# A change to a kernel

A Trainium2 kernel in raw Bass. Each change is traced through the code before it is run; then its result is given, and at the end why.

## The inputs

From the reference program:

~~~python
D_MODEL = 1024
BATCH = 1
SEQ = 512
DEPTH = 1
N_HEADS_A = 8
HEAD_DIM = 64
WIDTH_A = N_HEADS_A * HEAD_DIM
IDX_HEADS = 8
IDX_DIM = 64
TOPK_MAX = 256
N_HEADS_B = 8
WIDTH_B = N_HEADS_B * HEAD_DIM
N_BUCKETS = 32
MAX_DISTANCE = 128
PEER_HEADS = 8
N_KEYS = 128
N_EXPERTS = N_KEYS * N_KEYS
PEER_QDIM = 256
PEER_HALF = PEER_QDIM // 2
PEER_TOPK = 16
Q_BLOCK = 128
TOK_CHUNK = 128
EPS = 1e-6
IN_SPLIT_SIZES = (WIDTH_A, WIDTH_A, WIDTH_A,
                  IDX_HEADS * IDX_DIM, IDX_DIM, IDX_HEADS,
                  WIDTH_B, WIDTH_B, WIDTH_B,
                  D_MODEL, D_MODEL)
IN_WIDTH = 3 * WIDTH_A + IDX_HEADS * IDX_DIM + IDX_DIM + IDX_HEADS + 3 * WIDTH_B + 2 * D_MODEL
CHUNK = 64
N_META = 16
D_MIX = D_MODEL
D_ATTN = D_MIX // 2
N_HEADS = D_ATTN // HEAD_DIM
D_POOL = D_MIX - D_ATTN
POOL_WINDOWS = (2, 4, 8, 16)
N_POOL_GROUPS = len(POOL_WINDOWS)
POOL_GROUP_DIM = D_POOL // N_POOL_GROUPS
D_IN = 3 * D_ATTN + N_HEADS + D_POOL
def setup_inputs(seed=0):
    out = dict(first_inputs(seed))
    for name, value in second_inputs(seed + 1).items():
        if name != "x":
            out[name + "_2"] = value
    return out
def setup_inputs(seed=0):
    import zlib
    import numpy as np
    out = dict(_drawn_inputs(seed))
    spreads = {}
    factors = {'b_ada': 5.187,
     'norm1_g': 4.415,
     'norm2_g': 3.623,
     'rel_bias': 3.854,
     'q_norm_w_2': 6.209,
     'k_norm_w_2': 8.0}
    for name, (base, spread) in spreads.items():
        noise = np.random.default_rng([zlib.crc32(name.encode()), seed]).standard_normal(out[name].shape)
        drawn = base * np.exp(spread * noise) if base else spread * noise
        out[name] = __import__('jax').numpy.asarray(drawn.astype(out[name].dtype))
    for name, factor in factors.items():
        out[name] = (out[name] * factor).astype(out[name].dtype)
    return out
~~~

## The kernel

This version passes the check below. Parts that the changes do not touch are left out, as marked.

~~~python
import concourse.bass as bass
from concourse import mybir
from contextlib import ExitStack, contextmanager
P = 128
D = 1024
KT = D // P
T = 512
TT = T // P
META = 16
L2 = META + T
NH, DH = 8, 64
HP = NH // 2
TOPK = 128
BUCKETS = 32
REL = T + P - 1
PH, NK, PK = 8, 128, 16
ADA = 6 * D // P
FF = 2816 // P
EPS = 1e-6
GATED, TAKEN = -1e30, -3e38
SLOTS = 4
HIGHS = 2
SLOT = 8
HEADS = TT * PH
FIRST, EARLY = 2, 4
PARTS, BEST_PART = 12, 7
IDX_SCALE = 64 ** -0.5 * 8 ** -0.5
B_ADA, G1, G2, GF, N1, N2, QN, PS, BF = 0, 48, 56, 64, 72, 80, 88, 90, 94
B_FG = 96
SMALL = B_FG + KT * NH
S_QK, S_KI, S_WI, S_V, S_GATE = 0, 20, 21, 22, 30
S_PROJ, S_OUT, S_WQ = 46, 54, 62
FIRST_BLOCK = 78
B_IN, B_V, B_POOL, B_OUT, B_UP, B_DOWN, BLOCK = 0, 12, 16, 17, 25, 69, 93
TILES = FIRST_BLOCK + BLOCK
RING_TILES = FIRST_BLOCK + 2 * BLOCK
V_QK, V_KI, V_WI, V_PROJ, V_OUT = 0, 20, 21, 22, 30
A_V, A_GATE, A_WQ = 0, 4, 20
SQ0, MS = [0, 8], [0, 1]
# ... lines 40 to 48 stand in the diff
    for n in range(HEADS * PK):
        if todo and (n // PK >= EARLY or n % PK < PARTS):
            at[n].append(todo.pop(0))
# ... lines 52 to 59 stand in the diff
    table, count, sums = {}, [0] * 8, [0] * 8
    for g in range(2):
        turn = 0
        def claim(name, *banks):
            table[(g, *name)] = [(b, count[b], sums[b]) for b in banks]
            for b in banks:
                count[b] += 1
                sums[b] += name[0] not in BY_TILE and name[0] != "y"
        def next_bank(*name):
            nonlocal turn
            claim(name, ROTATE[g][turn % len(ROTATE[g])])
            turn += 1
        next_bank("final")
        next_bank("norm")
        for m in range(12):
            next_bank("in", m)
            if 3 <= m < 11:
                next_bank("square", m - 3)
        next_bank("forget")
        for b in range(3 - g):
            next_bank("v", b)
        for b in range(2):
            next_bank("pool", b)
        for u in range(16):
            i = 2 * g + u % 2
            if g == 0:
                claim(("scores", u), 1)
                claim(("turned", u), 2)
            else:
                claim(("scores", u), 2 * (u % 2), *([2 * (u % 2) + 1] if i == 3 else []))
                claim(("turned", u), 4 + u % 2)
                if i == 3:
                    claim(("turned_meta", u), 6)
            if u % 4 == 0:
                claim(("y", u // 4), 3 if g == 0 else 7)
# ... lines 95 to 109 stand in the diff
    def until(self, t):
        assert t >= self.t, (t, self.t)
        while self.t < t:
            self.t += 1
            yield
class Signal:
    CREDIT = 4
    def __init__(self, sem):
        self.sem = sem
    def ready(self, n):
        return n + 1 + self.CREDIT
    def free(self, n, depth):
        return n + 1 + self.CREDIT - depth
class Steps:
    def __init__(self, eng, sem):
        self.eng, self.sem, self.n, self.shift = eng, sem, 0, 0
    def __call__(self, instruction):
        instruction.then_inc(self.sem, 1)
        self.n += 1
    def wait(self):
        self.eng.wait_ge(self.sem, self.shift + self.n)
    @contextmanager
    def loop(self, count, per):
        with self.eng.Fori(0, count) as i:
            base, shift = self.n, self.shift
            self.shift = shift + i * per
            yield i
            assert self.n - base == per, (self.n - base, per)
        self.n, self.shift = base + per * count, shift
def program(nc, xT, metaT, cond, w_ada, small, onehot, rel_bias, w_stream, sub_keys, experts, outT):
    f32, u32, f32r = mybir.dt.float32, mybir.dt.uint32, mybir.dt.float32r
    ALU, ACT, AX = mybir.AluOpType, mybir.ActivationFunctionType, mybir.AxisListType.X
    rel_dram = nc.dram_tensor("rel_rows", (NH, REL + 1), f32, kind="Internal").ap()
    ctx = ExitStack()
    with ctx:
        def sb(name, shape, dtype=f32):
            return ctx.enter_context(nc.sbuf_tensor(name, shape, dtype))
        place = {}
        def sb_placed(name, shape, dtype=f32):
            place[name] = -(-nc.sbuf_base // 32) * 32
            return sb(name, shape, dtype)
        def over(name, shape, other, dtype=f32r, start=0):
            return nc.alloc_sbuf_tensor_at(name, shape, dtype, offset=place[other] + 4 * start)
        def sem(name):
            return ctx.enter_context(nc.semaphore(name))
        x = sb("x", [P, KT, L2])
        hn = sb_placed("hn", [P, KT, L2])
# ... lines 157 to 207 left out
        probT = [take(TT, P) for _ in range(2)]
        stage = [take(T) for _ in range(2)]
# ... lines 210 to 227 left out
        az = [[take(T - P * i) for i in range(TT)] for _ in range(2)]
# ... lines 229 to 247 left out
        qh = [take(T) for _ in range(2)]
# ... lines 249 to 274 left out
        mix = nc.alloc_sbuf_tensor_at("mix", [P, KT, PAIR], f32, offset=place["hn"] + 4 * KT * WIDE[0])
# ... lines 276 to 300 left out
        silu = inside(tail_of_hn, 6 * PAIR, 2, PAIR)
        outb = silu
        act_ff = ([inside(w_rest, f * PAIR, PAIR) for f in range(8)] + [mix[:, f, :] for f in range(8)]
                  + [inside(tail_of_hn, f * PAIR, PAIR) for f in range(6)])
# ... lines 305 to 308 left out
        bank_free = [sem(f"bank_free{b}") for b in range(8)]
        def claimed(g, *name):
            return CLAIMS[(g, *name)]
        def wait_full(eng, g, *name):
            if name[0] in BY_TILE:
                first, each = BY_TILE[name[0]]
                eng.wait_ge(tile_done.sem, tile_done.ready(FIRST_BLOCK + g * BLOCK + first + each * name[1]))
            elif name[0] == "y":
                eng.wait_ge(values_done.sem, values_done.ready(16 * g + 4 * name[1] + 3))
            else:
                for b, _, n in claimed(g, *name):
                    eng.wait_ge(bank_full[b], n + 1)
            return bank_of(g, *name)
        def bank_of(g, *name):
            return CLAIMS[(g, *name)][0][0]
# ... lines 324 to 339 left out
        tile_done = signal("pe", "tile_done")
# ... lines 341 to 391 left out
        f_taken = signal("dve", "f_taken")
# ... lines 393 to 396 left out
        squared = signal("act", "squared")
# ... lines 398 to 428 left out
        def _(sp_eng):
# ... lines 430 to 434 left out
            def refill(q, j):
                eng.wait_ge(tile_done.sem, tile_done.ready(q * SLOTS + j))
                eng.dma_start(ring[:, j, :], w_stream[(q + 1) * SLOTS + j]).then_inc(ring_ready[j], 16)
            def store(g, m):
                eng.wait_ge(o_ready.sem, o_ready.ready(g * KT + m))
                eng.dma_start(outT[m * P:(m + 1) * P, g * PAIR:(g + 1) * PAIR], outb[:, m % 2, :])\
# ... lines 441 to 463 left out
            with eng.Fori(4, FIRST_BLOCK // SLOTS - 1) as q:
                for j in range(SLOTS):
                    refill(q, j)
            for n in range(FIRST_BLOCK // SLOTS * SLOTS, RING_TILES):
                g, t = divmod(n - FIRST_BLOCK, BLOCK)
                late = n - (FIRST_BLOCK + B_DOWN + 7)
                if late >= 0 and late % 3 == 0 and late < 3 * KT:
                    store(0, late // 3)
                eng.wait_ge(tile_done.sem, tile_done.ready(n - SLOTS))
                eng.dma_start(ring[:, n % SLOTS, :], w_stream[n if n < FIRST_BLOCK else FIRST_BLOCK + t])\
# ... lines 474 to 479 left out
        def _(pe):
# ... lines 481 to 487 left out
            def part(a, *index):
                return tuple(half[index] for half in a)
# ... lines 490 to 510 left out
            def tile_pair(t0, high):
                pe.wait_ge(w_split.sem, w_split.ready(t0 + 1))
                low = ring_low[:, t0 % SLOTS:t0 % SLOTS + 2, :]
                return tuple(a.rearrange("p c (k m) -> p k c m", m=P) for a in (high[:], low))
            def pair_by_token(b, w):
                for i in range(TT):
                    last = by_token(bank(b + i // 2, 2 * P, i % 2 * 2 * P), w, slice(META + i * P, META + (i + 1) * P))
                last.then_inc(tile_done.sem, 2)
# ... lines 519 to 528 left out
            with pe.Fori(0, 5) as q:
                for j in range(4):
                    w = tile(S_QK, j, q, 4)
                    pe.wait_ge(dense_dve.sem, dense_dve.free(q * 4 + j, 2))
                    dense(bank(j % 2), w, rhs, 0 if j == 0 else None).then_inc(tile_done.sem, 1)
            w = tile(S_KI, 0)
            pe.wait_ge(dense_dve.sem, dense_dve.free(V_KI, 2))
            dense(bank(0), w, rhs).then_inc(tile_done.sem, 1)
# ... lines 537 to 541 left out
            last.then_inc(tile_done.sem, 1)
# ... lines 543 to 560 left out
            with pe.Fori(0, HP) as q:
# ... lines 562 to 585 left out
                for u in range(U + 2):
                    if u + 1 < U:
                        scores(u + 1)
                    if u % 2 == 1 and u < U:
                        w = tile(S_GATE, u // 2, q, 4)
                        pe.wait_ge(dense_act.sem, dense_act.free(A_GATE + q * 4 + u // 2, 2))
                        dense(bank(u // 2 % 2), w, rhs).then_inc(tile_done.sem, 1)
# ... lines 593 to 640 left out
            with pe.Fori(0, 2) as q:
                for j in range(4):
# ... lines 643 to 648 left out
                    last.then_inc(tile_done.sem, 1)
            pe.wait_ge(dense_dve.sem, dense_dve.ready(V_OUT - 1))
            with pe.Fori(0, 2) as q:
                for j in range(4):
                    w = tile(S_OUT, j, q, 4)
                    pe.wait_ge(dense_dve.sem, dense_dve.free(V_OUT + q * 4 + j, 2))
                    dense(bank(j % 2), w, (merged_high, merged_low)).then_inc(tile_done.sem, 1)
            norm(1)
            pe.wait_ge(keys_loaded, 16)
            def query(j, q=0, per=0):
                w = tile(S_WQ, j, q, per)
                pe.wait_ge(dense_act.sem, dense_act.free(A_WQ + q * per + j, 2))
                dense(bank(j % 2), w, rhs, 1 if j == 0 else None).then_inc(tile_done.sem, 1)
            def key_scores(j, q=0, per=0):
                pe.wait_ge(dense_act.sem, dense_act.ready(A_WQ + q * per + j))
                pe.wait_ge(key_taken.sem, key_taken.free(q * per + j, 2))
                for i in range(TT):
                    last = mm(bank(2 + j % 2, P, i * P), qh[j % 2][:, i * P:(i + 1) * P],
                              keys[:, q * per + j, :], start=True, stop=True)
                last.then_inc(key_done.sem, 1)
            def token_rows(n):
                tokens = slice(META + n * P, META + (n + 1) * P)
                pe.wait_ge(htok_taken.sem, htok_taken.free(n, 1))
                if n:
                    pe.wait_ge(key_taken.sem, key_taken.ready(15))
                for k in range(KT):
                    out = bank(6 if n == 0 else 2, P, k * P)
                    mm(out, hn_high[:, k, tokens], ident_r[:], start=True, stop=False)
                    last = mm(out, hn_low[:, k, tokens], ident_r[:], start=False, stop=True)
                last.then_inc(htok_done.sem, 1)
            query(0)
            for j in range(7):
                query(j + 1)
                key_scores(j)
                if j == 1:
                    token_rows(0)
            key_scores(7)
            def combine(n):
                j, c = n // P, n % P
                if c == 0:
                    pe.wait_ge(acc_done.sem, acc_done.free(j, 1))
                pe.wait_ge(diag_done.sem, diag_done.ready(n + 1))
                for a in range(2):
                    for odd in range(2):
                        s = (n + odd) % SLOT
                        for t in range(2):
                            k = slice(HALF * t, HALF * t + HALF)
                            b = t ^ odd
                            last = mm(bank(4 + 2 * odd + a)[HALF * b:HALF * b + HALF, :], diag[k, s, :],
                                      rows[k, s, D + a * 512:D + (a + 1) * 512], start=c == 0, stop=c == P - 2)
                        if a == 1:
                            last.then_inc(rows_used.sem, 1)
            def turn(j, part_of):
                if part_of == 0:
                    pe.wait_ge(acc_done.sem, acc_done.ready(j))
# ... lines 704 to 711 stand in the diff
                    mm(bank(0, P, c * P), acc[:, 0, own_k], ident[:], start=True, stop=False)
                    last = mm(bank(0, P, c * P), acc[:, 1, own_k], turned, start=False, stop=True)
                last.then_inc(f_done.sem, 1)
            def block2(g):
                ticks = Ticks()
                lo, wide = LO[g], WIDE[g]
                meta = wide - PAIR
                ring_at = FIRST_BLOCK + g * BLOCK
                def taken(*name):
                    for b, seq, _ in claimed(g, *name):
                        if seq:
                            pe.wait_ge(bank_free[b], seq)
                    return bank_of(g, *name)
                def weights(t):
                    n = ring_at + t
                    pe.wait_ge(ring_ready[n % SLOTS], 16 * (n // SLOTS + 1))
                    return ring[:, n % SLOTS, :]
                def stationary(t):
                    return weights(t).rearrange("p (k m) -> p k m", m=P)
                def mean_square(k, name, width, source):
                    b = bank_of(g, name)
                    pe.wait_ge(squared.sem, squared.ready((3 * g + source) * KT + k))
                    last = mm(bank(b, width), mean_ones[:], n_t[:, k, 0:width], start=k == 0, stop=k == KT - 1)
                    if k == KT - 1:
                        last.then_inc(bank_full[b], 1)
                for t in range(2):
                    yield from ticks.until(4 + t)
                    if t == 0:
                        taken("final")
                    for k in range(4 * t, 4 * t + 4):
                        mean_square(k, "final", PAIR, 0)
                for t in range(2):
                    yield from ticks.until(14 + t)
                    if t == 0:
                        taken("norm")
                    for k in range(4 * t, 4 * t + 4):
                        mean_square(k, "norm", wide, 1)
                for m in range(12):
                    yield from ticks.until(T_IN + 2 * m)
                    w = stationary(B_IN + m)
                    b = taken("in", m)
                    for k in range(KT):
                        if k == 4:
                            yield from ticks.until(T_IN + 2 * m + 1)
                        if k == 4 and 3 <= m < 11:
                            c = taken("square", m - 3)
# ... lines 758 to 763 left out
                    last.then_inc(tile_done.sem, 1)
# ... lines 765 to 770 left out
                for t in range(4):
                    for c in range(3 - g):
# ... lines 773 to 782 left out
                        if c == 2 - g:
                            last.then_inc(tile_done.sem, 1)
                yield from ticks.until(T_P)
                w = stationary(B_POOL)
                for c in range(4):
# ... lines 788 to 790 left out
                    last = mm(bank(b, PAIR, c % 2 * PAIR), w[:, c, :], pooled[:, c, :], start=True, stop=True)
                last.then_inc(tile_done.sem, 1)
# ... lines 793 to 848 left out
                for m in range(KT):
# ... lines 850 to 854 left out
                    for k in range(KT):
                        if k == 4:
                            yield from ticks.until(T_O + 2 * m + 1)
                        last = mm(bank(b, PAIR), w[:, k, :], mix[:, k, :], start=k == 0, stop=k == KT - 1)
                    last.then_inc(tile_done.sem, 1)
                for t in range(2):
                    yield from ticks.until(T_O + 20 + t)
                    if t == 0:
                        taken("norm2")
                    for k in range(4 * t, 4 * t + 4):
                        mean_square(k, "norm2", PAIR, 2)
                for t in range(2 * FF):
                    yield from ticks.until(T_U + 2 * t)
                    w = stationary(B_UP + t)
                    b = taken("up", t)
                    for k in range(KT):
                        if k == 4:
                            yield from ticks.until(T_U + 2 * t + 1)
                        if t == 0:
                            pe.wait_ge(nt_ready.sem, nt_ready.ready((2 * g + 1) * KT + k))
                        last = mm(bank(b, PAIR), w[:, k, :], n_t[:, k, 0:PAIR], start=k == 0, stop=k == KT - 1)
                    last.then_inc(tile_done.sem, 1)
                for m in range(KT):
                    b = bank_of(g, "down", m)
                    for f in range(FF):
                        if f % 4 == 0:
                            yield from ticks.until(T_D + 6 * m + f // 4)
                        if f == 0:
                            taken("down", m)
                        if f % 8 == 0:
                            w = stationary(B_DOWN + 3 * m + f // 8)
                        if m == 0:
                            pe.wait_ge(act_ready.sem, act_ready.ready(g * FF + f))
                        last = mm(bank(b, PAIR), w[:, f % 8, :], act_ff[f], start=f == 0, stop=f == FF - 1)
                        if f % 8 == 7 or f == FF - 1:
                            last.then_inc(tile_done.sem, 1)
                yield from ticks.until(T_END)
            pair = block2(0)
            for n in range(HEADS * PK):
                h, c = n // PK, n % PK
                if h < 4:
                    if c in (2, 8):
                        query(2 * h + 8 + (c == 8))
                    if c in (6, 12):
                        key_scores(2 * h + 8 + (c == 12))
                if h == 4 and c in (2, 6, 10):
                    token_rows((c + 2) // 4)
                if n % 2 == 0:
# ... lines 903 to 910 stand in the diff
                pass
            for _ in block2(1):
                pass
        @block.scalar
        def _(act):
            op = nc.scalar.activation
            start(act, "act")
            steps = Steps(act, own["act"])
            def hold():
                act.sem_inc(held["act"], 1)
            act.dma_start(cvec[:], cond.to_broadcast([P, D])).then_inc(cond_loaded, 16)
            act.dma_start(rel_sb[:], rel_bias).then_inc(onehot_loaded, 16)
            act.dma_start(onehot_sb, onehot).then_inc(onehot_loaded, 16)
            act.wait_ge(cond_loaded, 16)
            op(cvec[:], cvec[:], ACT.Silu).then_inc(cond_done.sem, 1)
            def high_parts(c, first, shift=None):
                for k in range(KT):
                    act.wait_ge(normed.sem, normed.ready(c * KT + k))
                    if shift is None:
                        ins = op(hn_high[:, k, first:], hn[:, k, first:], ACT.Copy)
                    else:
                        ins = op(hn_high[:, k, first:], hn[:, k, first:], ACT.Identity, bias=shift[:, k:k + 1])
                    ins.then_inc(high_ready.sem, 1)
            def inverse_root(sums, first):
                steps(op(rstd[:, first:], sums, ACT.Ln, bias=eps[:]))
                steps.wait()
                op(rstd[:, first:], rstd[:, first:], ACT.Exp, scale=-0.5).then_inc(root_ready.sem, 1)
            def norm(c, first=META):
                act.preload_act_table_set("natural_log_exp_and_others")
                for k in range(KT):
                    act.wait_ge(sq_used.sem, sq_used.free(SQ0[c] + k, 2))
                    op(sq[:, k % 2, first:], x[:, k, first:], ACT.Square).then_inc(sq_ready.sem, 1)
                act.wait_ge(sq_used.sem, sq_used.ready(SQ0[c] + KT - 1))
                inverse_root(bank(3), first)
            act.wait_ge(x_loaded, 16)
            norm(0, META)
            high_parts(0, META, mod[:, 0:KT])
            act.wait_ge(rel_stored, 16)
            def v_out(p):
                act.wait_ge(tile_done.sem, tile_done.ready(S_V + 2 * p + 1))
                op(v[:, :, 2 * P * p:2 * P * (p + 1)],
                   bank(2 * (p % 2), 1024).rearrange("p (a b) -> p a b", b=2 * P), ACT.Copy)\
                    .then_inc(dense_act.sem, 1)
            n = 0
            for i in range(1, TT):
                for h in range(NH):
                    act.wait_ge(idx_done.sem, idx_done.ready(n))
# ... lines 958 to 965 left out
            def gate(q, j):
                act.wait_ge(tile_done.sem, tile_done.ready(S_GATE + q * 4 + j))
# ... lines 968 to 1012 left out
            def query(j):
                act.wait_ge(tile_done.sem, tile_done.ready(S_WQ + j))
# ... lines 1015 to 1021 left out
                act.wait_ge(htok_done.sem, htok_done.ready(n))
                if n:
                    act.wait_ge(key_done.sem, key_done.ready(15))
                b = 2 if n else 6
                op(h_tok[:, n, :], psum[:, b * 512:(b + 2) * 512], ACT.Copy).then_inc(htok_taken.sem, 1)
            query(0)
            for j in range(7):
                query(j + 1)
                key_scores(j)
                if j == 1:
                    token_rows(0)
                if j in (2, 4):
                    best_weights(j // 2 - 1)
            key_scores(7)
            def diagonal(n):
                s = n % SLOT
                act.wait_ge(pre_done.sem, pre_done.ready(n))
                steps(op(pre[:, s:s + 1], pre[:, s:s + 1], ACT.Gelu))
                if n % PK == 0:
                    act.wait_ge(weighed.sem, weighed.ready(n // PK))
                steps.wait()
                steps(op(coef[:, s:s + 1], pre[:, s:s + 1], ACT.Copy, scale=wgt[:, n // P % 2, n % P:n % P + 1]))
                if n >= SLOT:
                    act.wait_ge(rows_used.sem, rows_used.free(n, SLOT))
                steps.wait()
                if n == 0:
                    act.wait_ge(pair_ready.sem, pair_ready.ready(0))
                op(diag[:, s, :], ident_pair, ACT.Copy, scale=coef[:, s:s + 1]).then_inc(diag_done.sem, 1)
            def sum_out(j):
                act.wait_ge(rows_used.sem, rows_used.ready(j * P + P - 1))
                act.wait_ge(f_done.sem, f_done.free(j, 1))
                op(acc[:], psum[:, 4 * 512:8 * 512].rearrange("p (a b) -> p a b", b=D), ACT.Copy)\
                    .then_inc(acc_done.sem, 1)
            def block2(g):
                ticks = Ticks()
                lo, wide = LO[g], WIDE[g]
                meta = wide - PAIR
                cols = slice(lo, lo + wide)
                def full(*name):
                    return wait_full(act, g, *name)
                def square(k, first, source):
                    op(n_t[:, k, 0:lo + wide - first], x[:, k, first:lo + wide], ACT.Square).then_inc(squared.sem, 1)
                def root(slot, width, *name):
                    b = full(*name)
                    if g == 0:
                        act.preload_act_table_set("natural_log_exp_and_others")
                    steps(op(root2[slot][:, 0:width], bank(b, width), ACT.Ln, bias=eps[:]))
# ... lines 1069 to 1075 stand in the diff
                    yield from ticks.until(k // 2)
                    square(k, lo + meta, 0)
                yield from ticks.until(8)
                root(0, PAIR, "final")
                for k in range(KT):
                    yield from ticks.until(10 + k // 2)
                    act.wait_ge(final_ready.sem, final_ready.ready(g * KT + k))
                    if g == 0 and k == 0:
                        act.wait_ge(meta_loaded, 16)
                    square(k, lo, 1)
                yield from ticks.until(18)
                root(0, wide, "norm")
                for m in range(12):
                    if m < 12:
                        yield from ticks.until(T_IN + 2 * m + 4)
                        b = full("in", m)
                        if m == 0 and g == 0:
                            act.wait_ge(chosen.sem, chosen.ready(3 * PH - 1))
                        dst = (q2[:, m % 4, 0:wide], k2[:, m % 4, cols], u2[:, m % 4, cols])[m // 4]
                        ins = op(dst, bank(b, wide), ACT.Copy)
                        ins.then_inc(in_ready.sem, 1)
                        if m < 8:
                            if m >= 3:
                                full("square", m - 3)
                            steps(op(square2[:, m % 3, 0:wide], bank(b, wide), ACT.Square))
                            steps.wait()
                            act.sem_inc(square2_ready.sem, 1)
                        act.wait_ge(in_ready.sem, in_ready.ready(g * 12 + m))
                        act.sem_inc(bank_free[b], 1)
                    if 3 <= m < 11:
                        if m >= 5:
                            act.wait_ge(root2_used.sem, root2_used.ready(g * 8 + m - 5))
                        root((m - 3) % 2, wide, "square", m - 3)
                yield from ticks.until(T_FG + 4)
                act.wait_ge(forget_ready.sem, forget_ready.ready(g))
                if g == 0:
                    act.preload_act_table_set("natural_log_exp_and_others")
                steps(op(logs[0:NH, 0:wide], logs[0:NH, 0:wide], ACT.Exp, scale=-1.0))
                steps.wait()
                op(logs[0:NH, 0:wide], logs[0:NH, 0:wide], ACT.Ln, bias=1.0).then_inc(forget_log.sem, 1)
                for c in range(3 - g):
                    yield from ticks.until(T_V + 12 + c)
                    b = full("v", c)
                    if c == 2:
                        ins = op(v_meta[0:META, :], bank(b)[0:META, :], ACT.Copy)
                    else:
                        ins = op(v2[2 * g + c], bank(b), ACT.Copy)
                    steps(ins)
                    steps.wait()
                    act.sem_inc(v2_ready.sem, 1)
                    act.sem_inc(bank_free[b], 1)
                for c in range(4):
                    yield from ticks.until(T_P + 3 + c // 2)
                    b = full("pool", c // 2)
                    ins = op(mix[:, 4 + c, :], bank(b, PAIR, c % 2 * PAIR), ACT.Copy, scale=vec[:, PS + c:PS + c + 1])
                    if c % 2 == 0:
                        ins.then_inc(mix_ready.sem, 1)
                    else:
# ... lines 1134 to 1136 left out
                        act.sem_inc(bank_free[b], 1)
                def exponents(u):
# ... lines 1139 to 1146 left out
                    for c, _, _ in claimed(g, "scores", u):
                        act.sem_inc(bank_free[c], 1)
# ... lines 1149 to 1153 left out
                def copy_turned(u):
# ... lines 1155 to 1162 left out
                    if i == 3:
                        c = full("turned_meta", u)
                        op(to[0:META, 4, :], bank(c, P)[0:META, :], ACT.Copy).then_inc(bank_free[c], 1)
# ... lines 1166 to 1169 left out
                    act.sem_inc(bank_free[b], 1)
                    if i == 3:
                        act.wait_ge(bank_free[c], claimed(g, "turned_meta", u)[0][1] + 1)
                    act.sem_inc(prob_t_ready.sem, 1)
                for u in range(19):
                    yield from ticks.until(T_A + 3 * u + 3)
                    if u < 16:
                        exponents(u)
                    if u % 4 == 2 and u > 2:
                        b = full("y", u // 4 - 1)
                        steps(op(mix[:, u // 4 - 1, :], bank(b, PAIR), ACT.Copy))
                        steps.wait()
                        act.sem_inc(mix_ready.sem, 1)
                        act.sem_inc(bank_free[b], 1)
                    if u < 16:
                        yield from ticks.until(T_A + 3 * u + 4)
                        normalize(u)
                    if 1 <= u <= 16:
                        yield from ticks.until(T_A + 3 * u + 5)
                        copy_turned(u - 1)
                for k in range(KT):
                    yield from ticks.until(T_O + 2 * k + 5)
                    act.wait_ge(x2_ready.sem, x2_ready.ready(g * KT + k))
                    square(k, lo + meta, 2)
                yield from ticks.until(T_O + 24)
                root(0, PAIR, "norm2")
                for f in range(FF):
                    yield from ticks.until(T_U + 4 * f + 4)
                    b = full("up", 2 * f)
                    if f >= 2:
                        act.wait_ge(act_ready.sem, act_ready.ready(g * FF + f - 2))
                    steps(op(silu[:, f % 2, :], bank(b, PAIR), ACT.Silu))
                    steps.wait()
                    act.sem_inc(silu_ready.sem, 1)
                    act.sem_inc(bank_free[b], 1)
                yield from ticks.until(T_END)
            pair = block2(0)
            for n in range(HEADS * PK):
                h, c = n // PK, n % PK
                diagonal(n)
                for choice, p in PLAN[n]:
                    if p == BEST_PART:
                        best_weights(choice)
                if h < 4:
                    if c in (3, 10):
                        query(2 * h + 8 + (c == 10))
                    if c in (7, 14):
                        key_scores(2 * h + 8 + (c == 14))
                if h == 4 and c in (4, 8, 12):
# ... lines 1219 to 1226 stand in the diff
            act.preload_act_table_set("natural_log_exp_and_others")
            for _ in block2(1):
                pass
        @block.gpsimd
        def _(pool):
            start(pool, "pool")
            steps = Steps(pool, own["pool"])
            select = nc.gpsimd.affine_select
            for a, value in ((ident, 0.0), (ones, 1.0), (neg_ones, -1.0), (neg_tri, -1.0),
                             (half_ones, 0.0), (mean_ones, 1.0 / D), (eps, EPS), (causal, 0.0), (strict, 0.0)):
                steps(nc.gpsimd.memset(a[:], value))
            steps(nc.gpsimd.iota(iota16[:], pattern=[[1, PK]], base=0, channel_multiplier=0,
                                 allow_small_or_imprecise_dtypes=True))
            steps.wait()
            steps(select(out=ident[:], in_=ident[:], compare_op=ALU.not_equal, fill=1.0, base=0,
                         pattern=[[-1, P]], channel_multiplier=1))
            steps(select(out=neg_tri[:], in_=neg_tri[:], compare_op=ALU.is_ge, fill=0.0, base=0,
                         pattern=[[-1, P]], channel_multiplier=1))
            steps(select(out=causal[:], in_=causal[:], compare_op=ALU.is_ge, fill=GATED, base=0,
                         pattern=[[-1, P]], channel_multiplier=1))
            steps(select(out=strict[:], in_=strict[:], compare_op=ALU.is_gt, fill=GATED, base=0,
                         pattern=[[1, P]], channel_multiplier=-1))
            steps.wait()
            steps(nc.gpsimd.tensor_tensor(ident_r[:], ident[:], ones[:], ALU.mult))
            for e in range(2):
                steps.wait()
                steps(nc.gpsimd.memset(half_ones[64 * e:64 * e + 64, 64 * e:64 * e + 64], 1.0 / DH))
            steps.wait()
            pool.sem_inc(consts_done, 1)
            def split_tile(n, q=0, per=0, high=None, depth=HIGHS):
                pool.wait_ge(ring_ready[n % SLOTS], 16 * (n // SLOTS + 1) + q * (16 * per // SLOTS))
                pool.wait_ge(tile_done.sem, tile_done.free(n + q * per, depth))
                pool.sem_inc(held["pool"], 1)
                if high is None:
                    high = w_high[:, n % HIGHS, :]
                raw, low = ring[:, n % SLOTS, :], ring_low[:, n % SLOTS, :]
                steps(nc.gpsimd.tensor_tensor(high.rearrange("p (a b) -> p a b", b=P),
                                              raw.rearrange("p (a b) -> p a b", b=P),
                                              ones[:].unsqueeze(1).to_broadcast([P, KT, P]), ALU.mult))
                steps.wait()
                steps(nc.gpsimd.tensor_tensor(low, raw, high.bitcast(f32), ALU.subtract))
                tell(pool, steps, w_split)
            def split(first, last):
                with steps.loop((last - first) // SLOTS, 2 * SLOTS) as q:
                    for j in range(SLOTS):
                        split_tile(first + j, q, SLOTS)
            def split_pairs(first, rounds, second_high):
                pool.wait_ge(tile_done.sem, tile_done.ready(first - 1))
# ... lines 1275 to 1326 left out
        def _(dve):
# ... lines 1328 to 1394 left out
            def qk_out(q, j):
                dve.wait_ge(tile_done.sem, tile_done.ready(S_QK + q * 4 + j))
# ... lines 1397 to 1406 left out
            dve.wait_ge(tile_done.sem, tile_done.ready(S_KI))
            steps(V.tensor_copy(ki[:], bank(0)))
            tell(dve, steps, dense_dve)
            dve.wait_ge(tile_done.sem, tile_done.ready(S_WI))
# ... lines 1411 to 1512 left out
            with steps.loop(2, 4 * 5) as q:
                for j in range(4):
# ... lines 1515 to 1517 left out
                    dve.wait_ge(tile_done.sem, tile_done.ready(S_PROJ + m))
# ... lines 1519 to 1525 left out
            with steps.loop(2, 4) as q:
                for j in range(4):
                    m = q * 4 + j
                    dve.wait_ge(tile_done.sem, tile_done.ready(S_OUT + m))
# ... lines 1530 to 1609 left out
            def add_tile(j, ks):
# ... lines 1611 to 1615 left out
                if ks[-1] % 4 == 3:
                    tell(dve, steps, f_taken)
            def block2(g):
                ticks = Ticks()
                lo, wide = LO[g], WIDE[g]
                meta = wide - PAIR
# ... lines 1622 to 1656 left out
                tell(dve, steps, bank_free[b])
# ... lines 1658 to 1660 left out
                for c in range(4):
                    dve.wait_ge(in_ready.sem, in_ready.ready(g * 12 + 8 + c))
                    base = lo + meta - META
                    u = u2[:, c, base:base + META + PAIR]
                    src, at = u, 0
                    for a in range(c + 1):
# ... lines 1667 to 1670 left out
                        steps(V.tensor_tensor(dst[:, at:META + PAIR], src[:, at:META + PAIR],
                                              src[:, at - (1 << a):META + PAIR - (1 << a)], ALU.add))
# ... lines 1673 to 1676 left out
                    steps(stt(pooled[:, c, :], src[:, META:META + PAIR], 1.0 / (2 << c), u[:, META:], ALU.mult, ALU.subtract))
# ... lines 1678 to 1703 left out
                for m in range(KT):
                    yield from ticks.until(T_O + 2 * m + 4)
                    b = full("out", m)
                    steps(V.tensor_tensor(x[:, m, tokens], bank(b, PAIR), x[:, m, tokens], ALU.add))
                    steps.wait()
                    dve.sem_inc(bank_free[b], 1)
                    dve.sem_inc(x2_ready.sem, 1)
                for k in range(KT):
                    yield from ticks.until(T_O + 25 + k // 2)
                    if k == 0:
                        roots(10)
                    scaled(k, n_t[:, k, 0:PAIR], x[:, k, tokens], N2).then_inc(nt_ready.sem, 1)
                for f in range(FF):
                    yield from ticks.until(T_U + 4 * f + 6)
                    b = full("up", 2 * f + 1)
                    dve.wait_ge(silu_ready.sem, silu_ready.ready(g * FF + f))
                    steps(V.tensor_tensor(act_ff[f], silu[:, f % 2, :], bank(b, PAIR), ALU.mult))
                    steps.wait()
                    dve.sem_inc(act_ready.sem, 1)
                    dve.sem_inc(bank_free[b], 1)
                for m in range(KT):
                    yield from ticks.until(T_D + 6 * m + 8)
                    b = full("down", m)
                    n = g * KT + m
                    if n >= 2:
                        dve.wait_ge(out_stored[m % 2], 16 * (n // 2))
                    steps(V.tensor_tensor(outb[:, m % 2, :], bank(b, PAIR), x[:, m, tokens], ALU.add))
                    steps.wait()
                    dve.sem_inc(o_ready.sem, 1)
                    dve.sem_inc(bank_free[b], 1)
                yield from ticks.until(T_END)
            for n in range(FIRST):
                for _ in choose(n):
                    pass
            steps(V.tensor_tensor(ident_pair, ident[:, 0:HALF], ident[:, HALF:P], ALU.add))
            tell(dve, steps, pair_ready)
            dve.wait_ge(htok_taken.sem, htok_taken.ready(0))
            choosing = {}
            pair = block2(0)
            for n in range(HEADS * PK):
                if n % P == 0 and n:
                    dve.wait_ge(htok_taken.sem, htok_taken.ready(n // P))
                dots(n)
                for choice, p in PLAN[n]:
                    if p == 0:
                        choosing = choose(choice)
                    next(choosing)
# ... lines 1751 to 1758 stand in the diff
                pass
            for _ in block2(1):
                pass
def tiles(w):
    k, m = w.shape
    return w.reshape(k // P, P, m // P, P).transpose(2, 1, 0, 3).reshape(m // P, P, k)
def columns(vector):
    return vector.reshape(-1, P).T
def kernel(**inputs):
    import numpy as np
    import concourse.bacc as bacc
    from concourse.bass_utils import run_bass_kernel_spmd
    a = {n: np.asarray(v) for n, v in inputs.items()}
    w_in = a["w_in"][0]
    cut = np.split(w_in, np.cumsum([512, 512, 512, 512, 64, 8, 512, 512, 512, 1024]), axis=1)
    qa, ka, va, qi, ki, wi, qb, kb, vb, ga, gb = cut
    w_in2 = a["w_in_2"][0]
    q2, k2, v2, fg, u2 = np.split(w_in2, np.cumsum([512, 512, 512, 8]), axis=1)
    pad = lambda w, m: np.concatenate([w, np.zeros((w.shape[0], m - w.shape[1]), w.dtype)], axis=1)
    both = np.concatenate([a["w_proj_a"][0], a["w_proj_b"][0]], axis=0)
    gate, up = tiles(a["w_gate_2"][0]), tiles(a["w_up_2"][0])
    down = tiles(a["w_down_2"][0])
    down = np.concatenate([down, np.zeros((KT, P, (24 - FF) * P), down.dtype)], axis=2)
    down = down.reshape(KT, P, 3, D).transpose(0, 2, 1, 3).reshape(3 * KT, P, D)
    pools = pad(a["w_pool_2"][0].transpose(1, 0, 2).reshape(P, 4 * P), D)[None]
    v_rows = v2.reshape(4, 2, P, 512).transpose(0, 2, 1, 3).reshape(4, P, D)
    stream = np.concatenate([
        tiles(np.concatenate([qi, ka, qa, kb, qb], axis=1)), tiles(np.concatenate([ki, ki], axis=1)),
        tiles(pad(wi, P)), tiles(np.concatenate([va, vb, ga, gb], axis=1)), tiles(both),
        tiles(a["w_out"][0]), tiles(a["peer_wq"][0]), tiles(np.concatenate([q2, k2, u2], axis=1)),
        v_rows, pools, tiles(a["w_out_2"][0]),
        np.stack([gate, up], axis=1).reshape(2 * FF, P, D), down], axis=0)
    assert stream.shape[0] == TILES, stream.shape
    twice = lambda w: np.concatenate([w, w])
    small = np.concatenate([
        columns(a["b_ada"][0]), columns(a["norm1_g"][0]), columns(a["norm2_g"][0]), columns(a["final_g"]),
        columns(a["norm1_w_2"][0]), columns(a["norm2_w_2"][0]), columns(twice(a["q_norm_w_2"][0])),
        columns(twice(a["k_norm_w_2"][0])), columns(a["pool_scale_2"][0]),
        np.concatenate([a["b_fgate_2"][0], np.zeros(P - NH, w_in.dtype)])[:, None],
        np.zeros((P, 1), w_in.dtype), fg.reshape(KT, P, NH).transpose(1, 0, 2).reshape(P, KT * NH)], axis=1)
    dist = np.arange(REL) - (P - 1)
    far = BUCKETS // 2 + (np.log(np.maximum(dist, 1).astype(np.float32) / (BUCKETS // 2))
                          / np.float32(np.log(128 / (BUCKETS // 2))) * (BUCKETS // 2)).astype(np.int32)
    bucket = np.where(dist < BUCKETS // 2, np.maximum(dist, 0), np.minimum(far, BUCKETS - 1))
    onehot = (np.arange(BUCKETS)[:, None] == bucket[None]).astype(np.float32)
    arrays = {
# ... lines 1805 to 1818 left out
~~~

## The check

Each version is built for the chip and then run in the instruction-level simulator with its race detector on. The run must end, and the outputs must be finite and agree with the reference within bounds. A version can fail by a data race, a semaphore race, a deadlock, NaN or inf, wrong values, a read of memory that it has not written, or a refusal by the build. The simulator fills memory that was never written with NaN and refuses most reads of bytes that still belong to an earlier tile. The race detector takes semaphore waits and drains, with what follows from them, as order. Queue order serves between TensorE's matmuls and transposes, except in the row-tile case below; on another engine it does not order a compute instruction's write after an earlier compute instruction's read, whatever the distance. It also counts as data races, when nothing orders them, two engines on one PSUM bank and 32-partition quadrant, reads included; two matmuls from different row tiles of one tiling mode into one bank and quadrant; and two Pool instructions in which different Q7 cores both read or both write the same 16 partitions, the cores being counted from each operand's start partition. A wait on an engine's compute instruction covers its earlier compute instructions. Most reads of SBUF or PSUM bytes last written under another tensor's name are refused, padding included.

## Change 1, to the kernel above

~~~diff
--- before.py
+++ after.py
@@ -40,9 +40,8 @@
 PAIR = 2 * P
 LO = [0, META + PAIR]
 WIDE = [META + PAIR, PAIR]
-FIRST_TICK = PAIR + 20
 T_IN, T_FG, T_V, T_POOLED, T_P, T_A, T_O, T_U, T_D, T_END = 20, 44, 46, 47, 59, 62, 120, 146, 234, 285
-ROTATE = [(0, 1, 2, 3), tuple(range(8))]
+ROTATE = [tuple(range(8)), tuple(range(8))]
 def choose_plan():
     todo = [(c, p) for c in range(FIRST, HEADS) for p in range(PARTS)]
     at = [[] for _ in range(HEADS * PK)]
@@ -52,8 +51,6 @@
     assert not todo
     return at
 PLAN = choose_plan()
-def ticks_at(n):
-    return 0 if n < FIRST_TICK else 1 + (n % 4 == 0)
 BY_TILE = {"in": (B_IN, 1), "v": (B_V + 3, 0), "pool": (B_POOL, 0), "out": (B_OUT, 1), "up": (B_UP, 1),
            "down": (B_DOWN + 2, 3)}
 def bank_claims():
@@ -95,15 +92,13 @@
         for m in range(KT):
             claim(("out", m), (1, 2)[m % 2] if g == 0 else m % 4)
         claim(("norm2",), 3 if g == 0 else 4)
-        late = (1, 2, 3) if g == 0 else range(8)
+        late = range(8)
         for t in range(2 * FF):
             claim(("up", t), late[t % len(late)])
         for m in range(KT):
             claim(("down", m), late[(2 * FF + m) % len(late)])
-        if g == 0:
-            ours = count[0]
-    return table, ours
-CLAIMS, FIRST_CLAIMS = bank_claims()
+    return table
+CLAIMS = bank_claims()
 class Ticks:
     def __init__(self):
         self.t = 0
@@ -704,8 +699,6 @@
                     if j == 0:
                         pe.wait_ge(dense_act.sem, dense_act.ready(A_WQ + 15))
                 pe.wait_ge(f_taken.sem, f_taken.free(2 * j + part_of, 1))
-                if j == 2 and part_of == 0:
-                    pe.wait_ge(bank_free[0], FIRST_CLAIMS)
                 turned = ident[:].rearrange("p (a b) -> p a b", b=HALF)[:, ::-1, :]
                 for c in range(4):
                     own_k = slice((4 * part_of + c) * P, (4 * part_of + c + 1) * P)
@@ -903,8 +896,6 @@
                     combine(n)
                 if n >= P and n % P in (6, 14):
                     turn(n // P - 1, n % P // 8)
-                for _ in range(ticks_at(n)):
-                    next(pair, None)
             turn(TT - 1, 0)
             turn(TT - 1, 1)
             for _ in pair:
@@ -1069,7 +1060,7 @@
                     tell(act, steps, bank_free[b])
                     op(root2[slot][:, 0:width], root2[slot][:, 0:width], ACT.Exp, scale=-0.5).then_inc(root2_ready.sem, 1)
                 if g == 0:
-                    act.wait_ge(f_taken.sem, f_taken.ready(3))
+                    act.wait_ge(f_taken.sem, f_taken.ready(7))
                 else:
                     act.wait_ge(f_taken.sem, f_taken.ready(7))
                 for k in range(KT):
@@ -1219,8 +1210,6 @@
                     token_rows(c // 4)
                 if n >= P and n % P == 1:
                     sum_out(n // P - 1)
-                for _ in range(ticks_at(n)):
-                    next(pair, None)
             sum_out(TT - 1)
             for _ in pair:
                 pass
@@ -1751,8 +1740,6 @@
                 if n >= P and n % P in (9, 10, 17, 18):
                     k = 2 * (n % P % 8 - 1) + 4 * (n % P // 16)
                     add_tile(n // P - 1, range(k, k + 2))
-                for _ in range(ticks_at(n)):
-                    next(pair, None)
             add_tile(TT - 1, range(4))
             add_tile(TT - 1, range(4, KT))
             for _ in pair:
~~~

### Trace

1. Hunks in order.
 - `FIRST_TICK` and `ticks_at` go, and `ROTATE[0]` changes from `(0, 1, 2, 3)` to banks 0..7.
 - `late` becomes `range(8)` for both g, changing the banks of `up` and `down` in g=0.
 - `bank_claims` returns only `table`, and `FIRST_CLAIMS` goes.
 - PE `turn` loses `pe.wait_ge(bank_free[0], FIRST_CLAIMS)` at j=2.
 - The PE, ACT and DVE expert loops lose their `next(pair, None)` calls, so block2(0) runs wholly after those loops.
 - ACT at g=0 waits for `f_taken.ready(7)` instead of `ready(3)`.

2. Python side. `late[t % len(late)]` works on a range. `return table` stands at function level, as the old return did. `pair = block2(0)` is still created on three engines and drained by `for _ in pair: pass`. A generator runs nothing before its first `next`, so its waits and step counts are emitted at the drain. `Steps.n` and `Ticks.t` then advance in emission order, so no count is skewed. The Pool and SP parts are partly left out. The diff shows no tick call removed from them, so nothing printed there depends on the interleaving.

3. Does the new wait `f_taken.ready(7)` ever get met? DVE adds at n % P in (9, 10, 17, 18).
 - At 9, k = 2*(1-1)+0 = 0. At 10, k=2 and `ks[-1]`=3, which tells.
 - At 17, k=4. At 18, k=6 and `ks[-1]`=7, which tells.
 - This happens for n//P-1 = 0, 1, 2, giving six tells.
 - After the loop `add_tile(3, range(4))` and `add_tile(3, range(4, KT))` add two more, eight in all. `ready(7)` = 12, the initial credit 4 plus 8.

4. Is there a cycle in front of it? ACT runs `sum_out(3)` before draining its pair. That needs `rows_used.ready(511)`, incremented by PE combines in its loop, and `f_done.free(3, 1)`, met by the third turn. PE then issues `turn(3, 0)`, which waits `acc_done.ready(3)` from that sum_out. It also waits `f_taken.free(6, 1)` = 10, met by the sixth tell. `turn(3, 1)` waits for 11, met by DVE's `add_tile(3, range(4))`. DVE emits both adds before its pair. No engine enters block2(0) with an owed increment behind it, so the chain finishes.

5. The removed wait on `bank_free[0]`. It kept turn(2) off bank 0 while the interleaved block still held claims there. Now every turn precedes block2(0) in PE order. The opposite hazard is the block's first write to bank 0, "final", against DVE's read of turn(3, 1). "final" has seq 0 and so no `bank_free` wait. `mean_square`, however, begins with `pe.wait_ge(squared.sem, ...)`. ACT makes the first square only after `f_taken.ready(7)`, which follows DVE's last read of bank 0. The order is DVE, ACT, PE, all by semaphores.

6. Banks 4..7 are new for g=0. They last held the combine accumulators. Rotation by hand gives final 0, norm 1, in0 2, in1 3, in2 4, in3 5, square0 6, in4 7. The first write to bank 4 is therefore in2. The last reader of 4..7 is `sum_out(3)`, `op(acc[:], psum[:, 4 * 512:8 * 512]...).then_inc(acc_done.sem, 1)`, and `turn(3, 0)` waits for it on PE. The combines use half-array row tiles. They are complete before that ACT read (`rows_used` wait), so a full-array matmul cannot overlap them in one bank.

7. Banks 1, 2 and 3 at their first claims. `query` and `key_scores` use 0..3, and `token_rows` 1..3 use 2 and 3. ACT's reads of them (query, key_scores, token_rows) are earlier in its queue. A completed ACT instruction covers earlier ones, and PE waits on `squared`. DVE's earlier reads of these banks come before its last `f_taken` tell, which is also behind that wait. Closed for banks 1 to 3.

8. Do simultaneous claims ever land on one bank? g=0 has 2 + 12 + 8 + 1 + 3 + 2 = 28 rotated claims. forget is index 22, bank 6. v is 23, 24, 25, on banks 7, 0, 1, three distinct banks for the three accumulators interleaved over t. pool is 26, 27, on banks 2, 3. An `in` and the `square` starting at its k == 4 are neighbours in the rotation, so they differ too. in11 is index 21, bank 5. Width 272 of fp32 fits in 512.

9. The fixed claims after the rotation: scores use 1, turned 2, y 3. Bank 1's previous claim is v2, bank 2's is pool 0, bank 3's is pool 1. Under the old modulo 4, indices 25, 26 and 27 also gave 1, 2 and 3. The sequence numbers differ, but `taken` reads them from the same recomputed table and each consumer increments once per claim. `bank_full` thresholds come from `sums`, recomputed in the same `claim`. `out` on (1, 2) and `norm2` on 3 keep their predecessors.

10. `up` and `down` in g=0. up t uses t % 8, so t=0 uses bank 0 (previous claim v1), t=3 uses bank 3 (norm2), t=7 uses bank 7 (v0) and t=43 uses bank 3. Even t is released by ACT after `silu`, odd t by DVE after `act_ff`. down m uses (44+m) % 8, giving 4, 5, 6, 7, 0, 1, 2, 3. Can ACT's and DVE's increments of one `bank_free` be mistaken for each other? down 0 on bank 4 follows up 36 there. PE passes `bank_free[4]` at the full count before writing, so DVE's later increment is ordered after ACT's through PE. Could PE wait on a release that needs its own later tile? up 8 waits for up 0, which needs only up 0's tile_done. up 9 waits for up 1, whose DVE consumer needs silu 0, from up 0. No cycle.

11. The join into block2(1). final takes bank 0 and norm bank 1, after down 4 and down 5. Their `taken` waits use the cumulative `count`, kept across g because `count` is created outside the loop. `turned_meta` at bank 6 exists only for g=1 and has its own wait.

12. SBUF reuse. block2(0) overlays parts of the finished phase (`mix` behind `hn`, `act_ff` in `w_rest`, `q2` behind `chosen.ready(3 * PH - 1)`). Moving all of it after the expert loop only places it later than those readers, and no expert step follows it to reuse the bytes. `chosen` 24 is reached inside the loop. Some overlay definitions are left out. The printed order makes none tighter.

13. Activation tables. After the last `diagonal` Gelu, the g=0 `root` calls `preload_act_table_set("natural_log_exp_and_others")` before its Ln. After g=0's Silu, the preload before block2(1) remains. The Trainium skill says a function missing from the active set gives wrong values without a fault, but the back end puts a load before every activation that needs one. No sequence loses its set.

14. SP's ring. Tile n waits for `tile_done.ready(n - SLOTS)`. PE consumes tiles in the same stream order as before, since queries finish at h<4 and the block starts at tile 78. The first block tiles simply rest in their four slots. `store(0, ...)` sits in stream order after down tiles that produce its `o_ready`: the store at late=0 precedes loading `B_DOWN+7`, whose slot predecessors cover down 0.

15. Weighing. The change serialises the first pair of the second block behind the expert loop and widens its bank rotation. The riskiest new access is the block's writes into bank 0 and the accumulator banks 4..7. They are closed by `act.wait_ge(f_taken.sem, f_taken.ready(7))` followed by PE's `squared` wait, with `acc_done.ready(3)` for banks 4..7. No printed line shows a fault, and the remaining doubt is in the left-out lines. The forecast is a pass, only slower.

Verdict before the run: it passes the check (chance of passing: 91 in 100).

### Result

The version failed with a data race.

~~~text
RaceCondition: Single-core race (core 0)
WRITE(n_t_58) without proper synchronization with prior op READ(n_t_58) which is PE instruction #5519, but this WRITE is only synchronized with PE instructions through #5518.
Prior Instruction I-6132 :  PE Matmult wait:S[bank_free3]>=14 out=[dt.float32@psum_set+1536:[[4096, 128], [1, 256]]] in=[dt.float32@n_t_58_set:[[2176, 128], [1, 256]], dt.float32@ring_set+2048:[[4096, 128], [1, 128]]] start_tensor_calc=True stop_tensor_calc=False tile_size=(128, 128) tile_position=(0, 0) 
Current Instruction I-12490 : ACT Activation wait:S[f_taken]>=12 out=[dt.float32@n_t_58_set:[[2176, 128], [1, 256]]] in=[dt.float32@x_set+272:[[4224, 128], [1, 256]], 0, 1, 0] func=ActivationFunctionType.Square  update:S[squared]++1
~~~

## Trying a fix

The message sets ACT's `Square` for g=1 (x offset 272 is `lo`) against a PE read of n_t at k=0. That read is `up` 43 of g=0: bank 3, claim count 14, ring slot 2 for tile 146. ACT's last g=0 wait on PE covers `up` 42 only; DVE takes `up` 43. The write's wait, `f_taken` at 12, is `ready(7)`. Before the change 295 ticks fitted in the expert loop, more than the 285 of the pair, so DVE's last two `add_tile` tells followed its whole block2(0). Removing the three tick calls put those tells before it. ACT needs an order after PE's and DVE's g=0 work, for n_t and likely root2 alike. `o_ready.ready(KT - 1)` supplies both; a wait on `tile_done` for `up` 43 would cover only PE.

~~~diff
--- before.py
+++ after.py
@@ -1063,5 +1063,5 @@
                     act.wait_ge(f_taken.sem, f_taken.ready(7))
                 else:
-                    act.wait_ge(f_taken.sem, f_taken.ready(7))
+                    act.wait_ge(o_ready.sem, o_ready.ready(KT - 1))
                 for k in range(KT):
                     yield from ticks.until(k // 2)
~~~

DVE raises `o_ready` for m=7 only after the last `down` tile, so ACT's g=1 squares follow `up` 43 and all DVE work of g=0; PE follows through `squared`. The count is 4 + 8 = 12. Nothing in g=0 needs ACT's g=1, and `store(0, m)` waits only on tiles already loaded, so no cycle appears. Later `o_ready` increments follow the counted ones on DVE. What remains is a hidden fault in left-out lines of the join or of the wider bank rotation. Chance of passing: 87 in 100.

The patched version passed the check.

The run confirms the order for `n_t`; it was not run on a chip. The patch cures the race but over-orders. The reported race needs only an order after PE's `up` 43; the patch also holds ACT's first g=1 squares behind the `down` phase of g=0, as the wait did in the passing kernel. "would cover only PE" is false: PE's `up` 0 waits on `nt_ready`, so a wait for `up` 43 also covers DVE's norm2 scaling. The remark on root2 guessed at left-out lines.

## Why change 1 failed

The rule is the check's, with the Trainium skill's statement that engines synchronise only through semaphores. In the passing kernel `up` 43 preceded PE's last turns, and DVE's last `f_taken` tells depend on those turns, so the wait ordered ACT after that read. A chip has the same unordered overwrite. No wait in the code puts PE's read first (not run).

The trace in hindsight. Step 11, the join into block2(1), looked only at PSUM banks, and step 12 concluded wrongly "The printed order makes none tighter." Step 12 assumed that moving block2(0) later affects only the readers before it. The move also removes the expert work between block2(0) and block2(1). Step 3 computed `ready(7)` = 12 and step 5 used it for g=0, but no step asked what the identical wait in the g=1 branch still proves once g=0 has passed it. The printed code showed the gap: `square` writes `n_t`, and PE's `up` loop reads it for all 44 tiles. ACT's last `act_ready` wait in g=0 reaches only f - 2 = 19, and ACT has nothing in the `down` phase. Step 15's "No printed line shows a fault" is false for the same reason. The bank recounts of steps 8 to 11 hold.

To carry over. When interleaved work is moved behind a loop, recheck each wait whose increments used to follow that work and now come before it: for a buffer reused by the next block, find the wait that covers its last reader, including tiles that another engine consumes.
